# A change to a kernel

A Trainium2 kernel in raw Bass. Each change is traced through the code before it is run; then its result is given, and at the end why.

## The inputs

From the reference program:

~~~python
D_MODEL = 1024
BATCH = 1
SEQ = 256
DEPTH = 1
CHUNK = 64
N_MEM = 256
EPS = 1e-6
SB_HEADS = 8
SB_HEAD_DIM = 64
SB_WIDTH = SB_HEADS * SB_HEAD_DIM
SB_Q_BLOCK = 128
GDN_HEADS = 4
GDN_HEAD_DIM = 128
GDN_WIDTH = GDN_HEADS * GDN_HEAD_DIM
CONV_WIDTH = 4
X_HEADS = 4
X_HEAD_DIM = D_MODEL // X_HEADS
PEER_HEADS = 8
PEER_KEYS = 128
PEER_EXPERTS = PEER_KEYS * PEER_KEYS
PEER_TOPK = 16
PEER_QDIM = 256
PEER_TOKEN_BLOCK = 128
IN_SPLIT_SIZES = (SB_WIDTH, SB_WIDTH, SB_WIDTH, GDN_WIDTH, GDN_WIDTH, GDN_WIDTH, GDN_WIDTH,
                  GDN_HEADS, GDN_HEADS, D_MODEL, D_MODEL)
IN_COLS = 3 * SB_WIDTH + 4 * GDN_WIDTH + 2 * GDN_HEADS + 2 * D_MODEL
DEPTH_2 = 2
D_FF = 2816
NSA_HEADS = 8
NSA_KV_GROUPS = 2
HEAD_DIM = 64
NSA_WIDTH = NSA_HEADS * HEAD_DIM
KV_WIDTH = NSA_KV_GROUPS * HEAD_DIM
CMP_BLOCK = 32
CMP_STRIDE = 16
CMP_HIDDEN = 128
SLC_BLOCK = 64
RATIO = SLC_BLOCK // CMP_STRIDE
SLC_TOP_N = 16
WINDOW = 512
Q_BLOCK = 128
FORCE_BONUS = 1e4
CONV_K = 3
def setup_inputs(seed=0):
    out = dict(first_inputs(seed))
    for name, value in second_inputs(seed + 1).items():
        if name != "x":
            out[name + "_2"] = value
    return out
def setup_inputs(seed=0):
    import zlib
    import numpy as np
    out = dict(_drawn_inputs(seed))
    spreads = {}
    factors = {'g_cross': 3.41,
     'l0_cmp_pe_k_2': 8.0,
     'l1_ffn1_post_g_2': 2.889,
     'l1_w_dec1_2': 8.0,
     'l1_w_dec2_2': 8.0,
     'l1_k_k_2': 2.915,
     'l1_lnx_b_2': 5.228,
     'l1_ffn2_pre_g_2': 3.286,
     'l1_ffn2_post_g_2': 4.484}
    for name, (base, spread) in spreads.items():
        noise = np.random.default_rng([zlib.crc32(name.encode()), seed]).standard_normal(out[name].shape)
        drawn = base * np.exp(spread * noise) if base else spread * noise
        out[name] = __import__('jax').numpy.asarray(drawn.astype(out[name].dtype))
    for name, factor in factors.items():
        out[name] = (out[name] * factor).astype(out[name].dtype)
    return out
~~~

## The kernel

This version passes the check below. Parts that the changes do not touch are left out, as marked.

~~~python
from contextlib import ExitStack
import numpy as np
import concourse.bass as bass
from concourse import mybir
F32 = mybir.dt.float32
F32R = mybir.dt.float32r
U32 = mybir.dt.uint32
ACT = mybir.ActivationFunctionType
ALU = mybir.AluOpType
AX = mybir.AxisListType
P = 128
D = 1024
# ... lines 13 to 20 left out
PEER_HEADS, PEER_KEYS, TOPK = 8, 128, 16
# ... lines 22 to 37 left out
RING = 4
SPLIT = 4
# ... lines 40 to 74 left out
    tiles = {
        "ones": np.ones((P, P)), "identity": s == t, "head_ones": s // 64 == t // 64,
        "upto": s <= t, "neg_suffix": -1.0 * (s >= t), "neg_ones": -np.ones((P, P)),
        "strict": s < t,
        "causal0": np.where(t <= s, t - s, NEG),
        "causal1a": t - (P + s) + 0.0,
# ... lines 81 to 99 left out
class Signals:
    def __init__(self, bank):
        self.bank, self.names = bank, {}
    def __getitem__(self, name):
        if name not in self.names:
            self.names[name] = self.bank[len(self.names)]
# ... lines 106 to 119 left out
class Weights:
    def __init__(self, nc, ctx, dram):
        sb = lambda name, slots, dtype: ctx.enter_context(nc.sbuf_tensor(name, [P, slots, CHUNK], dtype))
        self.raw = sb("weights", RING, F32)
        self.high, self.low = sb("weights_high", SPLIT, F32R), sb("weights_low", SPLIT, F32R)
        self.filled = [ctx.enter_context(nc.semaphore(f"weights_filled{i}")) for i in range(RING)]
# ... lines 126 to 131 left out
        self.whole = range(queries_end - STREAM[queries][1] + SPLIT, queries_end)
# ... lines 133 to 139 left out
    def source(self, c):
        return self.early_places[c - self.early] if self.is_early(c) else self.raw[:, c % RING, :]
    def load_early(self, sp, places):
        self.early_places = places
        for c, place in enumerate(places):
            sp.dma_start(place, self.plan[self.early + c]).then_inc(self.early_filled[c], 16)
    def load_ahead(self, sp, first, count):
        for c in range(self.loaded, min(first + count + SPLIT + RING, len(self.plan))):
            if self.is_early(c):
                continue
            held = c - RING - (EARLY_CHUNKS if self.is_early(c - RING) else 0)
            if held >= 0:
                if held in self.whole:
                    sp.wait_ge(self.used, held + 1)
                else:
                    sp.wait_ge(self.split, self.divided(held))
            sp.dma_start(self.raw[:, c % RING, :], self.plan[c]).then_inc(self.filled[c % RING], 16)
            self.loaded = c + 1
    def wait_filled(self, act, c):
        if self.is_early(c):
            act.wait_ge(self.early_filled[c - self.early], 16)
        else:
            act.wait_ge(self.filled[c % RING], 16 * (c // RING + 1 - (EARLY_CHUNKS // RING if c > self.early else 0)))
    def round_high(self, act, used):
        for c in range(self.n_rounded, min(used + SPLIT, len(self.plan))):
# ... lines 165 to 167 left out
            if c >= SPLIT:
                act.wait_ge(self.used, c - SPLIT + 1)
            act.activation(self.high[:, c % SPLIT, :], self.source(c), ACT.Copy).then_inc(self.rounded, 1)
            self.n_rounded = c + 1
    def split_low(self, v, used):
        for c in range(self.n_split, min(used + SPLIT, len(self.plan))):
# ... lines 174 to 176 left out
            v.tensor_tensor(self.low[:, c % SPLIT, :], self.source(c),
                            self.high[:, c % SPLIT, :].bitcast(F32), ALU.subtract).then_inc(self.split, 1)
            self.n_split = c + 1
    def arrived(self, pe, width=P):
        c = self.taken
        self.taken += 1
        pe.wait_ge(self.split, self.divided(c))
        return Pair(*(part[:, c % SPLIT, :].rearrange("p (k n) -> p k n", n=width)
                      for part in (self.high, self.low)))
# ... lines 186 to 225 left out
        at, _ = COLUMN_AT[name]
# ... lines 227 to 243 left out
def load_and_norm(k, mem):
    S, stale = k.stage()
    with ExitStack() as ctx:
        squares, root = k.sbuf(ctx, "squares", KT, T), k.sbuf(ctx, "root", T)
        table_load = k.sbuf(ctx, "table_load", 1)
        with k.nc.Block() as block:
            @block.sync
            def _(sp):
# ... lines 252 to 254 left out
                k.w.load_ahead(sp, 0, -SPLIT)
# ... lines 256 to 293 left out
def keep_warm(k, pe, n, bank):
    for _ in range(n):
        pe.matmul(k.ps[:, bank, 0:T], k.const("identity"), k.consts[:, 0:2, :].rearrange("p a n -> p (a n)"),
# ... lines 297 to 316 left out
def token_chunk(k, pe, moving, n, width):
    tiles, count = k.w.arrived(pe, width), CHUNK // width
# ... lines 319 to 326 left out
def feature_tiles(k, pe, bank, moving, tiles):
    for t in range(KT):
        last = product(pe, k.ps[:, bank, 0:T], tiles[:, t, :], moving[:, t, :], start=t == 0, stop=t == KT - 1)
    last.then_inc(k.w.used, 1)
def project_residual(k, parts, gain, after, tokens=None, make=None):
    S, stale = k.stage()
    first = k.w.taken + (make.chunks if make else 0)
    base = 4 if make else 0
    with ExitStack() as ctx:
        squares, root = k.sbuf(ctx, "squares", KT, T), k.sbuf(ctx, "root", TB)
        table_load = k.sbuf(ctx, "table_load", 1)
        with k.nc.Block() as block:
            @block.sync
            def _(sp):
# ... lines 341 to 343 left out
                k.w.load_ahead(sp, first, KT - 1)
# ... lines 345 to 362 left out
            def _(pe):
                if make:
                    make.tensor(pe, S)
                    first_three = [k.w.arrived(pe) for _ in range(3)]
                    for t in range(KT):
                        pe.wait_ge(S["parts_ready"], t + 1)
                        for i, tiles in enumerate(first_three):
# ... lines 370 to 373 left out
                for i in range(3 if make else 0, KT):
                    if i >= 4:
                        pe.wait_ge(S["x_ready"], i - 3)
                    feature_tiles(k, pe, base + i % 4, parts, k.w.arrived(pe))
# ... lines 378 to 414 left out
class NsaHeads:
# ... lines 416 to 421 left out
    SCORES_AHEAD, AHEAD, BEHIND, RING = 3, 2, 2, 8
    def __init__(self, k, ctx, m):
        sb = lambda name, *shape: k.sbuf(ctx, name, *shape)
        self.k, self.m = k, m
        self.first = k.w.taken
        self.squares, self.scale = sb("squares", KT, T), sb("inverse_rms", 2, T)
# ... lines 428 to 433 left out
        n = self.N = len(self.items)
        self.p, self.p_t = sb("nsa_probs", self.RING, 2 * T), sb("nsa_probs_t", 4, 4, P)
# ... lines 436 to 448 left out
    def load(self, sp, S):
# ... lines 450 to 455 left out
        k.w.load_ahead(sp, self.first, NSA_CHUNKS)
    def tensor(self, pe, S):
# ... lines 458 to 512 left out
        def transposes(i):
# ... lines 514 to 517 left out
            for b in range(2):
                for c in range(tb + 1):
                    last = pe.transpose(k.ps[:, 4 + i % 2, P * (2 * b + c):P * (2 * b + c) + P],
                                        self.p[:, i % self.RING, T * b + P * c:T * b + P * c + P], k.const("identity"))
# ... lines 522 to 536 left out
        late_parts_tensor(k, pe, front, m["parts"], self.squares, 7)
        for i in range(3, NSA_CHUNKS):
# ... lines 539 to 545 left out
            tiles = k.w.arrived(pe)
            for t in range(KT):
                last = product(pe, k.ps[:, self.ring(i) % 4, 0:T], tiles[:, t, :], m["parts"][:, t, :], start=t == 0,
                               stop=t == KT - 1)
# ... lines 550 to 562 left out
        for i in range(self.N):
            if i + self.SCORES_AHEAD < self.N:
# ... lines 565 to 576 left out
        for i in range(self.N - self.BEHIND, self.N):
            outputs(i)
    def scalar(self, act, S):
        k, m, p, front = self.k, self.m, self.p, Front(S)
        high = m["parts"].high
        def exps(i):
            h, tb, g, j, keys, half, tok = self.at(i)
            act.wait_ge(S["max_ready"], i + 1)
            for b in range(2):
                part = p[:, i % self.RING, T * b:T * b + keys]
# ... lines 587 to 628 left out
        for i in range(self.N):
# ... lines 630 to 636 left out
            if i + self.AHEAD < self.N:
# ... lines 638 to 645 left out
    def vector(self, v, S, own):
        k, m, p, top, total, front = self.k, self.m, self.p, self.top, self.total, Front(S)
        pos, TAPS = m["pos"], CMP_STRIDE
        parts = m["parts"]
        c, c_top, c_total = self.compressed(), self.c_top, self.c_total
        by_key = lambda ap: ap.unsqueeze(2).broadcast_to([P, self.N, N_CMP])
        def biased(i, b):
# ... lines 653 to 655 left out
            if b == 0:
                v.wait_ge(S["scores_ready"], i + 1)
                if i >= self.RING:
                    v.wait_ge(S["transposed"], i - self.RING + 1)
            ins = v.tensor_tensor_reduce(out=p[:, i % self.RING, T * b:T * b + keys], in0=k.ps[:, 6 + i % 2, keys * b:keys * b + keys],
# ... lines 661 to 674 left out
        def gated(i):
            h, tb, g, j, keys, half, tok = self.at(i)
            v.wait_ge(S["inverses"], i + 1)
            for b in range(2):
                part = p[:, i % self.RING, T * b:T * b + keys]
# ... lines 680 to 682 left out
        def compressed_shifted():
            v.wait_ge(S["cmp_scores_ready"], self.N)
# ... lines 685 to 788 left out
        for i in range(self.N):
            ahead = i + self.AHEAD < self.N
# ... lines 791 to 806 left out
class RwkvNorm:
# ... lines 808 to 811 left out
        self.k, self.m, self.parts = k, m, parts
        sb = lambda name, *shape: k.sbuf(ctx, name, *shape)
        self.squares, self.spread = sb("head_squares", KT, T), sb("spread", RW_HEADS, RW_DIM)
# ... lines 815 to 819 left out
    def bank(self, q):
# ... lines 821 to 841 left out
    def scalar(self, act, S):
        k, m, y, norm = self.k, self.m, self.k.xn, self.norm
        for q in range(4):
            pair = slice(2 * q, 2 * q + 2)
            act.wait_ge(S["centred"], q + 1)
            act.activation(self.squares[:, pair, :], self.bank(q), ACT.Square).then_inc(S["head_squares"], 1)
# ... lines 848 to 857 left out
    def vector(self, v, S, own):
# ... lines 859 to 865 left out
        def scaled(q):
            v.wait_ge(S["spread_out"], q + 1)
            for t in (2 * q, 2 * q + 1):
                own.did(v.tensor_scalar(y[:, t, :], self.bank(q)[:, t % 2, :], k.column("l1_lnx_g_2", t), None, ALU.mult))
            own.settle()
            pair = slice(2 * q, 2 * q + 2)
            v.tensor_tensor(y[:, pair, :], y[:, pair, :], self.bank(4 + q), ALU.mult).then_inc(S["scaled"], 1)
# ... lines 873 to 896 left out
def project_late(k, gain, parts, make, banks=(0, 1, 2, 3), sum_bank=4):
    S, stale = k.stage()
    first = k.w.taken + make.chunks
    with ExitStack() as ctx:
        squares, root = k.sbuf(ctx, "squares", KT, T), k.sbuf(ctx, "root", T)
        table_load = k.sbuf(ctx, "table_load", 1)
        with k.nc.Block() as block:
            @block.sync
            def _(sp):
                clear(sp, stale)
                make.load(sp, S)
                k.w.load_ahead(sp, first, KT - 1)
            @block.scalar
            def _(act):
# ... lines 911 to 922 left out
                act.activation(root[:, :], k.ps[:, sum_bank, 0:T], ACT.Sqrt, bias=k.eps(), scale=1.0 / D)\
                   .then_inc(S["root_ready"], 1)
            @block.tensor
            def _(pe):
                make.tensor(pe, S)
                first_three = [k.w.arrived(pe) for _ in range(3)]
                for n, t in enumerate(make.order):
                    pe.wait_ge(S["parts_ready"], make.ready(n))
                    for i, tiles in enumerate(first_three):
# ... lines 932 to 935 left out
                for i in range(3, KT):
                    if i >= 4:
                        pe.wait_ge(S["tile_out"], i - 3)
                    feature_tiles(k, pe, banks[i % 4], parts, k.w.arrived(pe))
                pe.wait_ge(S["most_added"], 1)
                pe.matmul(k.ps[:, sum_bank, 0:T], k.const("ones"), squares[:, 0, :], start=True, stop=False)
                pe.wait_ge(S["squares_ready"], KT)
                pe.matmul(k.ps[:, sum_bank, 0:T], k.const("ones"), squares[:, KT - 1, :], start=False, stop=True)\
# ... lines 944 to 965 left out
def project_in(k, m, mem, mem_parts):
    S, stale = k.stage()
    first = k.w.taken
# ... lines 969 to 979 left out
    with k.nc.Block() as block:
        @block.sync
        def _(sp):
# ... lines 983 to 985 left out
            k.w.load_ahead(sp, first, SPLITS)
            sp.wait_ge(k.consts_loaded, 32)
        @block.tensor
        def _(pe):
            first_three = [k.w.arrived(pe) for _ in range(3)]
            for t in range(KT):
                pe.wait_ge(S["parts_ready"], t + 1)
                for bank, tiles in enumerate(first_three):
                    last = product(pe, k.ps[:, bank, 0:T], tiles[:, t, :], m["parts"][:, t, :], start=t == 0,
# ... lines 995 to 997 left out
            for i in range(3, ALL):
# ... lines 999 to 1018 left out
                feature_tiles(k, pe, ring(i) % 4, m["parts"], k.w.arrived(pe))
# ... lines 1020 to 1096 left out
                v.tensor_tensor(m["parts"].low[:, t, :], k.xn[:, t, :], m["parts"].high[:, t, :].bitcast(F32),
                                ALU.subtract).then_inc(S["parts_ready"], 1)
# ... lines 1099 to 1175 left out
        def _(pool):
            pool.wait_ge(S["mem_squares"], 2)
            for n, width in enumerate((4, 2, 1)):
# ... lines 1179 to 1182 left out
def stick_breaking(k, m):
    S, stale = k.stage()
    H, SEG, SKEW = SB_HEADS, 3 * P, 3
    first = k.w.taken
    with ExitStack() as ctx:
# ... lines 1188 to 1194 left out
        with k.nc.Block() as block:
            @block.sync
            def _(sp):
                clear(sp, stale)
                k.w.load_ahead(sp, first, 0)
# ... lines 1200 to 1294 left out
    first = level - (level - 1) % 2
# ... lines 1296 to 1304 left out
def invert_tensor(k, pe, S, lt, x, u, pc, groups):
# ... lines 1306 to 1323 left out
    for i in range(n):
# ... lines 1325 to 1330 left out
        for h in range(size):
            if level < LEVELS - 1:
                for q, part in enumerate(HALVES):
# ... lines 1334 to 1336 left out
                for q, part in enumerate(HALVES):
# ... lines 1338 to 1350 left out
def clear_updates(k, v, own, size):
    for bank in (1, 4):
        own.did(v.memset(k.ps[:, bank:bank + 2, 0:64 * size], 0.0))
# ... lines 1354 to 1360 left out
def invert_vector(k, v, S, x, u, pc, groups, negative=False):
# ... lines 1362 to 1374 left out
    for i in range(n):
# ... lines 1376 to 1379 left out
        if level < LEVELS - 1:
            for odd, (dst, bank) in enumerate(((x, 1), (u, 2))):
                part = level_columns(dst[:, g, :, :], level, odd)
                src = k.ps[:, 3 * (i % 2) + bank, 0:64 * size].rearrange("p (h n b) -> p h n b", h=size, b=1 << level)
# ... lines 1384 to 1390 left out
def gdn_chunks(k, m):
    S, stale = k.stage()
    H = GDN_HEADS
    q, kk, vv = (lambda h: m["qkv"][:, h, :]), (lambda h: m["qkv"][:, 4 + h, :]), (lambda h: m["qkv"][:, 8 + h, :])
    with ExitStack() as ctx:
# ... lines 1396 to 1411 left out
        with k.nc.Block() as block:
# ... lines 1413 to 1416 left out
            def _(pe):
                def transposes(tb, bank):
                    tok = slice(P * tb, P * tb + P)
                    for h in range(H):
                        cols = slice(P * h, P * h + P)
                        pe.transpose(k.ps[:, bank, cols], kk(h)[:, tok], k.const("identity"))
                        last = pe.transpose(k.ps[:, bank + 1, cols], vv(h)[:, tok], k.const("identity"))
# ... lines 1424 to 1431 left out
                for tb, (bank_k, bank_qk) in enumerate(((2, 3), (4, 5))):
# ... lines 1433 to 1481 left out
            def _(act):
# ... lines 1483 to 1485 left out
                def tokens(tb, bank):
                    act.wait_ge(S["tokens_ready"], tb + 1)
                    for h in range(H):
                        cols = slice(P * h, P * h + P)
                        act.activation(k_beta[:, tb, h, :], k.ps[:, bank, cols], ACT.Copy, scale=edge[:, tb, h:h + 1])
                        act.activation(k_dec[:, tb, h, :], k.ps[:, bank, cols], ACT.Copy, scale=tail[:, tb, h:h + 1])
                        last = act.activation(v_beta[:, tb, h, :], k.ps[:, bank + 1, cols], ACT.Copy,
# ... lines 1493 to 1572 left out
                    v.tensor_tensor(m["parts"].low[:, pair, :], m["o_sb"][:, pair, :], m["parts"].high[:, pair, :].bitcast(F32),
                                    ALU.subtract)
# ... lines 1575 to 1577 left out
class MergedBranches:
    chunks = KT
    def __init__(self, k, ctx, m, merged):
        self.k, self.m, self.merged, self.first = k, m, merged, k.w.taken
        sb, H = (lambda name, *shape: k.sbuf(ctx, name, *shape)), GDN_HEADS
        self.part, self.squares = sb("gated", 2, 2, T), sb("head_squares", H, T)
        self.norm, self.spread, self.select = sb("norms", 2, T), sb("spread", H, P), sb("select", 2 * H - 1)
        self.table_load = sb("table_load", 1)
    def load(self, sp):
        self.k.w.load_ahead(sp, self.first, KT)
    def tensor(self, pe, S):
        k, m, H = self.k, self.m, GDN_HEADS
        def branch(i, tiles, b, t):
            return product(pe, k.ps[:, i % 4, T * b:T * b + T], tiles[:, 4 * b + t, :], m["parts"][:, 4 * b + t, :],
                           start=t == 0, stop=t == 3)
        first_three = [k.w.arrived(pe) for _ in range(3)]
        for i, tiles in enumerate(first_three):
# ... lines 1595 to 1610 left out
        for t in range(4):
            pe.wait_ge(S["gated_low"], t + 1)
            for i, tiles in enumerate(first_three):
# ... lines 1614 to 1616 left out
        for i in range(3, KT):
            if i >= 4:
                pe.wait_ge(S["tile_gated"], i - 3)
            tiles = k.w.arrived(pe)
# ... lines 1621 to 1624 left out
    def vector(self, v, S, own):
        k, m, o, H, merged, first = self.k, self.m, self.m["o_gdn"], GDN_HEADS, self.merged, self.first
        bank = lambda i: k.ps[:, i % 4, :].rearrange("p (b n) -> p b n", b=2)
# ... lines 1628 to 1644 left out
            v.tensor_tensor(m["parts"].low[:, 4 + h, :], o[:, h, :], m["parts"].high[:, 4 + h, :].bitcast(F32),
                            ALU.subtract).then_inc(S["gated_low"], 1)
# ... lines 1647 to 1663 left out
        for i in range(KT):
# ... lines 1665 to 1667 left out
            v.tensor_tensor(self.part[:, i % 2, :, :], gates[:, :, i, :], bank(i), ALU.mult).then_inc(S["tile_gated"], 1)
# ... lines 1669 to 1676 left out
        k, m, o, H, first = self.k, self.m, self.m["o_gdn"], GDN_HEADS, self.first
# ... lines 1678 to 1696 left out
        m = {"parts": parts, "spare": mem, "w_ba": sb("w_ba", KT, 8), "rows": sb("gdn_rows", 8),
             "beta": sb("beta", TB, 4), "decay": sb("decay", 3, TB, 4),
             "z": sb("z_silu", 4, T), "squares": sb("squares_and_outputs", 8, T),
             "gates": sb("gates", 16, T), "qkv": sb("qkv", 12, T)}
# ... lines 1701 to 1715 left out
class CrossHeads:
    chunks = 3 * KT
    VALUES, QUERIES = KT, 2 * KT
    RING = 3
    def __init__(self, k, ctx, q, kk, v_tok, parts, mem_parts):
        self.k, self.q, self.kk, self.v_tok, self.parts, self.mem_parts = k, q, kk, v_tok, parts, mem_parts
        self.first = k.w.taken
        self.table_load = k.sbuf(ctx, "table_load", 1)
        n = self.N = X_HEADS * TB
# ... lines 1725 to 1729 left out
    def scores_bank(self, i):
        return self.k.ps[:, 4 + i % self.RING, 0:T]
    def copies(self, n):
        return n + 1 if n < self.VALUES else n + 1 - KT
    def items_behind(self, n):
        return range(n - self.chunks + self.RING, n - self.chunks + self.RING + 1) if n >= self.chunks - self.RING else ()
    def load(self, sp):
        self.k.w.load_ahead(sp, self.first, self.chunks)
    def tensor(self, pe, S):
        k, q, kk, v_tok = self.k, self.q, self.kk, self.v_tok
        def scores(i):
            h, tb = i // TB, i % TB
            if i >= self.RING:
                pe.wait_ge(S["exps_ready"], i - self.RING + 1)
# ... lines 1744 to 1771 left out
        for n in range(self.chunks):
# ... lines 1773 to 1777 left out
            feature_tiles(k, pe, n % 4, self.mem_parts if n < self.VALUES else self.parts, k.w.arrived(pe))
# ... lines 1779 to 1781 left out
        for h in range(X_HEADS):
            for i in range(TB * h + self.RING, min(TB * h + self.RING + TB, self.N)):
# ... lines 1784 to 1788 left out
    def scalar(self, act, S):
# ... lines 1790 to 1803 left out
        for n in range(self.chunks):
            k.w.round_high(act, self.first + n + 1)
            if n > self.chunks - self.RING:
                exps(n - self.chunks + self.RING - 1)
        exps(self.RING - 1)
        for h in range(X_HEADS):
# ... lines 1810 to 1812 left out
            for i in range(TB * h + self.RING, min(TB * h + self.RING + TB, self.N)):
# ... lines 1814 to 1817 left out
    def vector(self, v, S, own):
# ... lines 1819 to 1835 left out
                                self.parts.high[:, n, :].bitcast(F32), ALU.subtract).then_inc(S["parts_ready"], 1)
        for n, sign in enumerate((1, -1)):
            v.tensor_scalar(by_token[:, n, :], k.token_scale[:, :], sign * X_DIM ** -0.5, None, ALU.mult)\
             .then_inc(S["scales_ready"], 1)
        k.w.split_low(v, self.first)
        for n in range(self.chunks):
            v.wait_ge(k.w.used, self.first + n + 1)
            if n < self.VALUES or n >= self.QUERIES:
                out = self.kk[:, n, :] if n < self.VALUES else self.q[:, n - self.QUERIES, :]
                v.tensor_copy(out, k.ps[:, n % 4, 0:T]).then_inc(S["copied"], 1)
            elif n % 4 == 3:
                half = (n - self.VALUES) // 4
                for tb in range(TB):
                    last = v.tensor_copy(self.v_tok[:, tb, 512 * half:512 * half + 512], k.ps[:, 4 + 2 * half + tb, :])
                last.then_inc(S["values_out"], 1)
            k.w.split_low(v, self.first + n + 1)
            if n == self.QUERIES:
                v.wait_ge(S["scales_ready"], 2)
            if n > self.chunks - self.RING:
                maxima(n - self.chunks + self.RING - 1)
        maxima(self.RING - 1)
        for h in range(X_HEADS):
            if h >= 2:
                lows(h - 2)
            for tb in range(TB):
                probs(TB * h + tb)
            for i in range(TB * h + self.RING, min(TB * h + self.RING + TB, self.N)):
                maxima(i)
        lows(X_HEADS - 2)
        lows(X_HEADS - 1)
def peer(k, parts):
    with ExitStack() as ctx:
        peer_experts(k, ctx, parts)
def top16(v, own, values, spare, top, index, count):
    for i in range(count):
        own.did(v.max(top(i)[:, 0:8], values(i)))
    own.settle()
    for i in range(count):
        own.did(v.max_index(index(i)[:, 0:8], top(i)[:, 0:8], values(i)))
        own.did(v.match_replace(spare(i), top(i)[:, 0:8], values(i), -3e38))
    own.settle()
    for i in range(count):
        own.did(v.max(top(i)[:, 8:16], spare(i)))
    own.settle()
    for i in range(count):
        own.did(v.max_index(index(i)[:, 8:16], top(i)[:, 8:16], spare(i)))
    own.settle()
class Route:
    def __init__(self, k, ctx):
        H, K = PEER_HEADS, TOPK
        sb = lambda name, *shape, dtype=F32: k.sbuf(ctx, name, *shape, dtype=dtype)
        self.key_scores, self.spare = sb("key_scores", H, TB, PEER_KEYS), sb("key_scores_spare", TB, PEER_KEYS)
        self.tops, self.tops_at = sb("top", TB, 2 * H, K), sb("top_at", TB, 2 * H, K, dtype=U32)
        self.iota = k.const("misc")[:, 32:48]
        self.sums, self.sums_spare = sb("pair_sums", K * K), sb("pair_sums_spare", K * K)
        self.best, self.best_at = sb("best", K), sb("best_at", K, dtype=U32)
        self.place, self.place_f = sb("best_place", 2, K, dtype=U32), sb("best_place_f", 2, K)
        self.top_n, self.hot = sb("top_numbers", 2, K), sb("one_hot", 2 * K, K)
        self.key, self.total = sb("key_numbers", 2, K), sb("gate_sum", JOBS, 1)
        self.experts, self.gates = sb("experts", JOBS, K, dtype=U32), sb("expert_gates", JOBS, K)
    def scores(self, n):
        return self.key_scores[:, n % PEER_HEADS, :, :]
def peer_experts(k, ctx, parts):
    S, stale = k.stage()
    first = k.w.taken
    N, K = 2 * PEER_HEADS, TOPK
    SLOTS_ALL = JOBS * K
    EARLY_SLOT = V_RING - EARLY_CHUNKS
    SCORES_AT, FIRST, LAST_AHEAD = 2, 8, 12
    sb = lambda name, *shape, dtype=F32: k.sbuf(ctx, name, *shape, dtype=dtype)
    route = Route(k, ctx)
    q, keys = sb("peer_q", 2, T), sb("subkeys", N, PEER_KEYS)
    diagonal = keys
    totals = k.xn[:, :, :].rearrange("p n d -> p (n d)").rearrange("p (b d) -> p b d", b=TB)
    dots = sb("expert_dots", SLOTS_ALL)
    gelus, weights = sb("expert_gelus", SLOTS_ALL), sb("expert_weights", SLOTS_ALL)
    u_rows, v_rows = sb("u_rows", U_RING, D), sb("v_rows", V_RING, D)
    x_squares = route.key_scores
    block_of = lambda i: (i // K) % TB
    row_of = lambda bank: k.ps[:, bank:bank + 2, :].rearrange("p b n -> p (b n)")
# ... lines 1916 to 1922 stand in the diff
    with k.nc.Block() as block:
        @block.sync
        def _(sp):
            sp.dma_start(keys[:, 0:2, :], k.dram["subkeys"][:, 0:2, :]).then_inc(S["first_keys"], 16)
# ... lines 1927 to 1933 stand in the diff
        @block.tensor
        def _(pe):
            def key_scores(n):
                pe.wait_ge(S["queries_out"], n + 1)
                if n == 0:
                    pe.wait_ge(S["first_keys"], 16)
                if n == 2:
                    pe.wait_ge(S["keys_loaded"], 16)
                for tb in range(TB):
                    last = pe.matmul(score(n, tb), q[:, n % 2, P * tb:P * tb + P], keys[:, n, :], start=True, stop=True)
                last.then_inc(S["scores_ready"], 1)
            def queries(n):
                whole = n >= SPLIT
                tiles = k.w.arrived_whole(pe) if whole else k.w.arrived(pe)
                if n >= 2:
                    pe.wait_ge(S["scores_out"], TB * (n - 1))
                for t in range(KT):
                    if 0 < n < LAST_AHEAD and t == SCORES_AT:
                        key_scores(n - 1)
                    if whole:
                        last = pe.matmul(k.ps[:, n % 2, 0:T], tiles[:, t, :], k.xn[:, t, :], start=t == 0, stop=t == KT - 1)
                    else:
                        last = product(pe, k.ps[:, n % 2, 0:T], tiles[:, t, :], parts[:, t, :],
                                       start=t == 0, stop=t == KT - 1)
                last.then_inc(k.w.used, 1)
            def weighted_row(i):
                tb = block_of(i)
                pe.wait_ge(k.v_ready[i % V_RING], 16 * (i // V_RING + 1))
                pe.wait_ge(S["diagonals"], i + 1)
                for half in range(2):
                    last = pe.matmul(k.ps[:, sum_bank(tb) + half, :], diagonal[:, i % DIAGONALS, :],
                                     v_rows[:, i % V_RING, 512 * half:512 * half + 512],
                                     start=i < TB * K and i % K == 0, stop=i >= SLOTS_ALL - TB * K and i % K == K - 1)
                    if i == SLOTS_ALL - 1 and half == 0:
                        last.then_inc(S["first_half"], 1)
                last.then_inc(S["rows_used"], 1)
            for n in range(LAST_AHEAD):
                queries(n)
                if n == 3:
                    for i in range(4):
                        for t in range(4):
                            last = pe.transpose(k.ps[:, 4 + i, P * t:P * t + P],
                                                k.xn[:, 4 * (i % 2) + t, P * (i // 2):P * (i // 2) + P],
                                                k.const("identity"))
                        last.then_inc(S["transposed"], 1)
            for i in range(K):
                if i in QUERIES_AT:
                    queries(QUERIES_AT[i])
                weighted_row(i)
                if i in SCORES_BEHIND:
                    key_scores(SCORES_BEHIND[i])
            def sum_squares(tb, half):
                pe.wait_ge(S["x_squares"], 2 * tb + half + 1)
                for t in range(4 * half, 4 * half + 4):
                    pe.matmul(k.ps[:, X_SUM, P * tb:P * tb + P], k.const("ones"), x_squares[:, t, tb, :],
                              start=t == 0, stop=t == KT - 1, skip_group_check=tb == 1)
            def total_to_features(tb):
                for half in range(2):
                    pe.wait_ge(S["totals_out"], 2 * tb + half + 1)
                    for t in range(4):
                        at = P * (4 * half + t)
                        last = pe.transpose(k.ps[:, 4 + 2 * tb + half, P * t:P * t + P], totals[:, tb, at:at + P],
                                            k.const("identity"))
                    last.then_inc(S["features_ready"], 1)
            pe.wait_ge(S["scores_out"], TB * N)
            for i in range(K, SLOTS_ALL):
                if i == SLOTS_ALL - K + 6:
                    total_to_features(0)
                if i == SLOTS_ALL - 4:
                    sum_squares(0, 0)
                    sum_squares(0, 1)
                weighted_row(i)
            total_to_features(1)
            sum_squares(1, 0)
        @block.scalar
        def _(act):
            def gate_exps(j):
                act.wait_ge(S["shifted"], j + 1)
                act.activation(route.gates[:, j, :], route.gates[:, j, :], ACT.Exp, accum_out=route.total[:, j, :])\
                   .then_inc(S["gate_exps"], 1)
            def query_out(n):
                act.wait_ge(k.w.used, first + n + 1)
                if n >= 2:
# ... lines 2017 to 2075 left out
            for g in range(K // 2, len(groups)):
# ... lines 2077 to 2085 left out
                if i in ROUND_AT:
                    k.w.round_high(act, first + N - SPLIT + 1 + ROUND_AT.index(i))
# ... lines 2088 to 2111 left out
        def _(v):
# ... lines 2113 to 2176 left out
                h, tb = j // TB, j % TB
                own.did(v.tensor_copy(route.top_n[:, :, :], route.tops_at[:, tb, 2 * h:2 * h + 2, :]))
                own.did(v.tensor_scalar(route.place[:, 0, :], route.best_at[:, :], 4, None,
                                        ALU.logical_shift_right))
                own.did(v.tensor_scalar(route.place[:, 1, :], route.best_at[:, :], K - 1, None, ALU.bitwise_and))
                own.settle()
                own.did(v.tensor_copy(route.place_f[:, :, :], route.place[:, :, :]))
                own.settle()
                hot, places = route.hot[:, :, :], route.place_f[:, :, :].rearrange("p a i -> p (a i)")
                own.did(v.tensor_tensor(hot, places.unsqueeze(2).broadcast_to([P, 2 * K, K]),
                                        over(route.iota, 2 * K), ALU.is_equal))
                own.settle()
                hot4 = hot.rearrange("p (a i) j -> p a i j", a=2)
                own.did(v.tensor_tensor(hot4, hot4, route.top_n[:, :, :].unsqueeze(2).broadcast_to([P, 2, K, K]),
                                        ALU.mult))
                own.settle()
                own.did(v.tensor_reduce(route.key[:, :, :].rearrange("p a i -> p (a i)"), hot, AX.X, ALU.add))
                own.settle()
                own.did(v.scalar_tensor_tensor(route.key[:, 0, :], route.key[:, 0, :], float(PEER_KEYS),
                                               route.key[:, 1, :], ALU.mult, ALU.add))
                own.settle()
                at = 0 if j else FIRST
                v.tensor_copy(route.experts[:, j, at:], route.key[:, 0, at:]).then_inc(S["routed"], 1)
            def gates_of(j):
                v.wait_ge(S["gate_exps"], j + 1)
                own.did(v.reciprocal(route.total[:, j, :], route.total[:, j, :]))
                own.settle()
                v.tensor_scalar(route.gates[:, j, :], route.gates[:, j, :], route.total[:, j, :], None, ALU.mult)\
                 .then_inc(S["gates_ready"], 1)
            def add_features(tb):
                for half in range(2):
                    v.wait_ge(S["features_ready"], 2 * tb + half + 1)
                    part = k.x[:, 4 * half:4 * half + 4, P * tb:P * tb + P]
                    v.tensor_tensor(part, part, four(k.ps[:, 4 + 2 * tb + half, :]), ALU.add)\
                     .then_inc(S["features_added"], 1)
            k.w.split_low(v, first)
            top_keys(0)
            first_keys(1)
            first_experts()
            other_keys(1)
            pairs_of(0)
            shift_of(0)
            experts_of(0)
            top_keys(1, 1, 1)
            v.wait_ge(S["transposed"], 4)
            for i in range(SLOTS_ALL):
                j, s = i // K, i % K
                if i in SPLIT_AT:
                    k.w.split_low(v, first + N - SPLIT + 1 + SPLIT_AT.index(i))
                if i == 1:
                    pairs_of(1)
                    shift_of(1)
                if i == 2:
                    gates_of(0)
                if i == 7:
                    experts_of(1)
                for n in range(2, PEER_HEADS):
                    if i == KEYS_AT[n]:
                        top_keys(n)
                if i == 15:
                    gates_of(1)
                if i == 18:
                    pairs_of(2)
                    shift_of(2)
                if i == 20:
                    experts_of(2)
                if j and s == 12 and j + 1 < JOBS:
                    gates_of(j + 1)
                if j and s == 5 and j + 2 < JOBS:
                    pairs_of(j + 2)
                    shift_of(j + 2)
                if j and s == 9 and j + 2 < JOBS:
                    experts_of(j + 2)
                if s == 13 and j % 2 and PEER_HEADS // 2 <= j // 2 + 2 < PEER_HEADS:
                    keys_of(j // 2 + 2)
                if i == SLOTS_ALL - 7:
                    add_features(0)
                row = u_rows[:, i % U_RING, :]
                v.wait_ge(k.u_ready[i % U_RING], 16 * (i // U_RING + 1))
                v.tensor_tensor_reduce(out=row, in0=row,
# ... lines 2257 to 2265 stand in the diff
            last = pe.matmul(k.ps[:, sum_bank, 0:T], k.const("ones"), squares[:, t, :], start=t == 0, stop=t == KT - 1)
        return last
    for t in range(KT):
        if t in (2, 4, 6):
            sums(t // 2 - 1)
# ... lines 2271 to 2277 stand in the diff
def late_parts_scalar(k, act, S, src, gain, parts, squares):
    for q in range(4):
        act.wait_ge(S["x_ready"], q + 1)
        for t in (2 * q, 2 * q + 1):
            act.activation(parts.high[:, t, :], src[:, t, :], ACT.Copy, scale=k.column(gain, t)).then_inc(S["high_ready"], 1)
        act.activation(squares[:, 2 * q:2 * q + 2, :], src[:, 2 * q:2 * q + 2, :], ACT.Square).then_inc(S["squares_ready"], 1)
def late_parts_vector(k, v, S, src, gain, parts, update):
    update.first(0)
    update.second(0).then_inc(S["x_ready"], 1)
    for q in range(4):
        if q < 3:
            update.first(q + 1)
        for t in (2 * q, 2 * q + 1):
            v.wait_ge(S["high_ready"], t + 1)
            v.scalar_tensor_tensor(parts.low[:, t, :], src[:, t, :], k.column(gain, t), parts.high[:, t, :].bitcast(F32),
                                   ALU.mult, ALU.subtract).then_inc(S["parts_ready"], 1)
        if q < 3:
            update.second(q + 1).then_inc(S["x_ready"], 1)
def ffn(k, name, final=None):
    S, stale = k.stage()
    first = k.w.taken
    pre, post = f"{name}_pre_g_2", f"{name}_post_g_2"
    def up_done(f):
        return first + 2 * (f + 1) + max(f - 1, 0)
    with ExitStack() as ctx:
        sb = lambda name, *shape: k.sbuf(ctx, name, *shape)
        x_parts, h_parts = k.pair(ctx, "moving", KT, T), k.pair(ctx, "hidden", 2, T)
        gate, up, hidden = sb("gate", 2, T), sb("up", 2, T), sb("hidden_full", 2, T)
        squares, scale = sb("squares", KT, T), sb("inverse_rms", 2, T)
        table_load = sb("table_load", 1)
        if final:
            own_scale, last_squares = sb("own_inverse_rms", 2, T), sb("last_squares", 4, P)
        src = k.xn if final else k.x
        acc = k.ps[:, 4:8, :].rearrange("p b (two n) -> p (b two) n", two=2)
        with k.nc.Block() as block:
            @block.sync
            def _(sp):
                clear(sp, stale)
                k.w.load_ahead(sp, first, 3 * FT - 1)
            @block.tensor
            def _(pe):
                def ones_sum(bank, tiles, start, stop):
                    for i in range(tiles.shape[1]):
                        last = pe.matmul(k.ps[:, bank, 0:T], k.const("ones"), tiles[:, i, :], start=start and i == 0,
                                         stop=stop and i == tiles.shape[1] - 1)
                    return last
                def down(f):
                    tiles = k.w.arrived(pe)
                    pe.wait_ge(S["hidden_ready"], f + 1)
                    moving = h_parts[:, f % 2, :]
                    for o in range(KT):
                        for n, (w, m) in enumerate(((tiles.high, moving.high), (tiles.high, moving.low),
                                                    (tiles.low, moving.high))):
                            last = pe.matmul(acc[:, o, :], w[:, o, :], m, start=f == n == 0 and o % 2 == 0,
                                             stop=f == FT - 1 and n == 2, skip_group_check=True)
                        if f == FT - 1 and o in (1, 3, 5):
                            last.then_inc(S["pairs_done"], 1)
                    last.then_inc(k.w.used, 1)
                if final:
                    keep_warm(k, pe, 2, 3)
                    pe.wait_ge(S["last_squares"], 1)
                    for t in range(4):
# ... lines 2340 to 2351 stand in the diff
                pe.wait_ge(S["squares_ready"], 8)
                ones_sum(0, squares[:, 6:8, :], True, False)
                pe.wait_ge(S["most_added"], 1)
                ones_sum(0, squares[:, 0:1, :], False, True).then_inc(S["sum_ready"], 1)
                keep_warm(k, pe, 5, 1)
            @block.scalar
            def _(act):
                if final:
                    act.activation(last_squares[:, :, :], k.x[:, KT - 4:KT, P:T], ACT.Square).then_inc(S["last_squares"], 1)
                late_parts_scalar(k, act, S, src, pre, x_parts, squares)
                if final:
                    act.wait_ge(S["x_summed"], 1)
                    act.activation(own_scale[:, 0, :], k.ps[:, X_SUM, 0:T], ACT.Sqrt, bias=k.eps(), scale=1.0 / D)\
                       .then_inc(S["own_root"], 1)
                k.w.round_high(act, first)
                if final:
                    act.wait_ge(S["mean_ready"], 1)
                    act.activation(scale[:, 0, :], scale[:, 1, :], ACT.Sqrt).then_inc(S["root_ready"], 1)
                else:
                    act.wait_ge(S["sum_ready"], 1)
                    act.activation(scale[:, 0, :], k.ps[:, 4, 0:T], ACT.Sqrt, bias=k.eps(), scale=1.0 / D)\
                       .then_inc(S["root_ready"], 1)
                act.activation(table_load[:, :], k.const("ones")[:, 0:1], ACT.Silu)
                k.w.round_high(act, first + 1)
                for f in range(FT):
                    act.wait_ge(S["gate_scaled"], f + 1)
                    act.activation(gate[:, f % 2, :], gate[:, f % 2, :], ACT.Silu).then_inc(S["gate_ready"], 1)
                    if f == FT - 1:
                        act.activation(table_load[:, :], k.const("ones")[:, 0:1], ACT.Sqrt)
                    k.w.round_high(act, up_done(f + 1) if f + 1 < FT else first + 3 * FT - 1)
                for b in range(4):
                    if b < 3:
                        act.wait_ge(S["pairs_done"], b + 1)
                    else:
                        act.wait_ge(k.w.used, first + 3 * FT)
                    act.activation(squares[:, 2 * b:2 * b + 2, :], acc[:, 2 * b:2 * b + 2, :], ACT.Square)\
                       .then_inc(S["squares_ready"], 1)
                if final:
                    act.wait_ge(S["x_scaled"], 4)
                for t in (6, 7):
                    act.activation(k.xn[:, t, :], acc[:, t, :], ACT.Copy, scale=k.column(post, t))
                act.wait_ge(S["sum_ready"], 2)
                act.activation(scale[:, 0, :], k.ps[:, 0, 0:T], ACT.Sqrt, bias=k.eps(4), scale=4.0 / D)\
                   .then_inc(S["root_ready"], 1)
                for t in (4, 5):
                    act.activation(k.xn[:, t, :], acc[:, t, :], ACT.Copy, scale=k.column(post, t))
            @block.vector
            def _(v):
                own = Steps(v, S["vector_steps"])
                late_parts_vector(k, v, S, src, pre, x_parts, FinalGain(k, v, final) if final else LateBranch(k, v, own))
                if final:
                    v.wait_ge(S["own_root"], 1)
                    own.did(v.tensor_scalar(scale[:, 0, :], k.ps[:, X_SUM, 0:T], EPS / D, EPS * EPS, ALU.mult, ALU.add))
                k.w.split_low(v, first)
                if final:
                    own.settle()
                    v.wait_ge(S["sum_ready"], 1)
                    v.scalar_tensor_tensor(scale[:, 1, :], k.ps[:, 4, 0:T], 1.0 / D, scale[:, 0, :], ALU.mult, ALU.add)\
                     .then_inc(S["mean_ready"], 1)
                v.wait_ge(S["root_ready"], 1)
                own.did(v.reciprocal(scale[:, 1, :], scale[:, 0, :]))
                own.settle()
                for f in range(FT):
                    v.wait_ge(k.w.used, up_done(f) - 1)
                    v.tensor_tensor(gate[:, f % 2, :], k.ps[:, 2 * (f % 2), 0:T], scale[:, 1, :], ALU.mult)\
                     .then_inc(S["gate_scaled"], 1)
                    if f:
                        k.w.split_low(v, up_done(f) - 1)
                    v.wait_ge(k.w.used, up_done(f))
                    own.did(v.tensor_tensor(up[:, f % 2, :], k.ps[:, 2 * (f % 2) + 1, 0:T], scale[:, 1, :], ALU.mult))
                    own.settle()
                    if f == 0:
                        k.w.split_low(v, first + 1)
                    v.wait_ge(S["gate_ready"], f + 1)
                    own.did(v.tensor_tensor(hidden[:, f % 2, :], gate[:, f % 2, :], up[:, f % 2, :], ALU.mult))
                    own.settle()
                    if f >= 2:
                        v.wait_ge(k.w.used, first + 3 * (f - 2) + 5)
                    own.did(v.tensor_copy(h_parts.high[:, f % 2, :], hidden[:, f % 2, :]))
                    own.settle()
# ... lines 2432 to 2437 left out
                    if final and f == 1:
# ... lines 2439 to 2448 left out
                if final:
# ... lines 2450 to 2455 left out
            def _(pool):
                if final:
# ... lines 2458 to 2490 left out
def rwkv_mixer(k):
    with ExitStack() as ctx:
# ... lines 2493 to 2504 left out
        with ExitStack() as late:
            parts = k.pair(late, "moving", KT, T)
            project_late(k, "l1_mix_post_g_2", parts, RwkvNorm(k, late, m, parts), banks=(0, 1, 4, 5), sum_bank=2)
# ... lines 2508 to 2510 left out
def rwkv_project(k, m):
    S, stale = k.stage()
    first = k.w.taken
    RATE = -float(np.exp(-0.5))
    R, K, V, END = 0, KT, 2 * KT, 3 * KT
# ... lines 2516 to 2523 left out
    with ExitStack() as ctx:
# ... lines 2525 to 2537 left out
        squares = down[0][:, :, :].rearrange("p k n -> p (k n)").rearrange("p (i n) -> p i n", i=2)
# ... lines 2539 to 2546 left out
        two = lambda bank: k.ps[:, bank, :].rearrange("p (k n) -> p k n", k=2)
        moving = lambda c: mix[c // KT % 2]
        with k.nc.Block() as block:
            @block.sync
            def _(sp):
                clear(sp, stale)
                for n, name in enumerate(LORAS):
                    sp.dma_start(down[n][:, :, :], k.dram[f"w_{name}1"]).then_inc(S["lora_loaded"], 16)
                    sp.dma_start(up[n], k.dram[f"w_{name}2"]).then_inc(S["lora_loaded"], 16)
                k.w.load_ahead(sp, first, END)
            @block.tensor
            def _(pe):
# ... lines 2559 to 2574 left out
                def chunk_and_up(c, n):
                    tiles = k.w.arrived(pe)
# ... lines 2577 to 2617 left out
                first_three = [k.w.arrived(pe) for _ in range(3)]
                for t in range(KT):
                    pe.wait_ge(S["r_low"], t + 1)
                    for c, tiles in enumerate(first_three):
# ... lines 2622 to 2624 left out
                for c in range(2, END):
                    if c > 2:
# ... lines 2627 to 2633 left out
                        else:
                            feature_tiles(k, pe, c % 3, moving(c), k.w.arrived(pe))
# ... lines 2636 to 2650 left out
                for i, src in enumerate((m["a"], m["k"])):
# ... lines 2652 to 2660 left out
            def _(act):
                for i, name in enumerate(("strict", "upto") * 2 + ("level0",) * 4):
# ... lines 2663 to 2954 left out
def rwkv_chunk(k, m, tb):
    S, stale = k.stage()
# ... lines 2957 to 2966 left out
    with k.nc.Block() as block:
# ... lines 2968 to 3052 left out
        def _(v):
# ... lines 3054 to 3073 left out
            if tb == 0:
                v.wait_ge(S["state_ready"], 1)
                v.wait_ge(S["state_cleared"], 1)
                for q, part in enumerate(HALVES):
# ... lines 3078 to 3081 left out
    S, stale = k.stage()
# ... lines 3083 to 3097 left out
def build(nc, dram):
    with ExitStack() as ctx:
# ... lines 3100 to 3108 left out
        ffn(k, "l0_ffn1", final="g_final")
# ... lines 3110 to 3131 left out
    first = {n: v[0] for n, v in a.items() if v.ndim > 1 and v.shape[0] == 1}
    out = {"x": features(first["x"]), "mem": features(first["mem"]), "consts": const_tiles()}
    columns = []
    for name, tiles in COLUMNS:
# ... lines 3136 to 3199 left out
~~~

## The check

Each version is built for the chip and then run in the instruction-level simulator with its race detector on. The run must end, and the outputs must be finite and agree with the reference within bounds. A version can fail by a data race, a semaphore race, a deadlock, NaN or inf, wrong values, a read of memory that it has not written, or a refusal by the build. The simulator fills memory that was never written with NaN and refuses most reads of bytes that still belong to an earlier tile.

## Change 1, to the kernel above

~~~diff
--- before.py
+++ after.py
@@ -1916,7 +1916,7 @@
     sum_bank = lambda tb: 2 - 2 * tb
     tokens, sums = [row_of(4 + 2 * tb) for tb in range(TB)], [row_of(sum_bank(tb)) for tb in range(TB)]
     KEYS_AT = {0: 0, 1: 0, 2: 3, 3: 5, 4: 10, 5: 12, 6: 14, 7: 16}
-    ROUND_AT, SPLIT_AT = (40, 44, 48, 52), (44, 48, 52, 56)
+    ROUND_AT, SPLIT_AT = (40, 44), (44, 48)
     QUERIES_AT, SCORES_BEHIND = {8: 12, 12: 13, 14: 14, 15: 15}, {0: 11, 8: 12, 12: 13, 14: 14, 15: 15}
     score = lambda n, tb: k.ps[:, n % 2, T + P * tb:T + P * tb + P]
     groups = [(i, i + 1) for i in range(0, SLOTS_ALL - 2, 2)] + [(SLOTS_ALL - 2,), (SLOTS_ALL - 1,)]
@@ -1927,7 +1927,7 @@
             sp.dma_start(keys[:, 2:N, :], k.dram["subkeys"][:, 2:N, :]).then_inc(S["keys_loaded"], 16)
             k.w.load_early(sp, [v_rows[:, EARLY_SLOT + c, :] for c in range(EARLY_CHUNKS)])
             clear(sp, stale)
-            k.w.load_ahead(sp, first, N - RING)
+            k.w.load_ahead(sp, first, N - RING - SPLIT + len(SPLIT_AT))
             last = SLOTS_ALL - 1
             sp.wait_ge(k.v_ready[last % V_RING], 16 * (last // V_RING + 1))
             k.w.load_ahead(sp, first, N)
@@ -2257,9 +2257,9 @@
                                        in1=tokens[block_of(i)], scale=1.0, scalar=0.0, op0=ALU.mult, op1=ALU.add,
                                        accum_out=dots[:, i:i + 1]).then_inc(S["dots"], 1)
             add_features(1)
-def late_parts_tensor(k, pe, S, parts, squares, sum_bank, warm=6):
+def late_parts_tensor(k, pe, S, parts, squares, sum_bank, joint=3, warm=6):
     keep_warm(k, pe, warm, 3)
-    first_three = [k.w.arrived(pe) for _ in range(3)]
+    first_tiles = [k.w.arrived(pe) for _ in range(joint)]
     def sums(q):
         pe.wait_ge(S["squares_ready"], q + 1)
         for t in (2 * q, 2 * q + 1):
@@ -2271,7 +2271,7 @@
         if t == 6:
             sums(3).then_inc(S["sum_ready"], 1)
         pe.wait_ge(S["parts_ready"], t + 1)
-        for bank, tiles in enumerate(first_three):
+        for bank, tiles in enumerate(first_tiles):
             last = product(pe, k.ps[:, bank, 0:T], tiles[:, t, :], parts[:, t, :], start=t == 0, stop=t == KT - 1)
             if t == KT - 1:
                 last.then_inc(k.w.used, 1)
@@ -2340,12 +2340,12 @@
                         last = pe.matmul(k.ps[:, X_SUM, P:T], k.const("ones"), last_squares[:, t, :], start=False,
                                          stop=t == 3, skip_group_check=True)
                     last.then_inc(S["x_summed"], 1)
-                late_parts_tensor(k, pe, S, x_parts, squares, 4, warm=0 if final else 6)
+                late_parts_tensor(k, pe, S, x_parts, squares, 4, joint=2 if final else 3, warm=0 if final else 6)
                 for f in range(1, FT):
                     if f >= 2:
                         pe.wait_ge(S["hidden_ready"], f - 1)
                     for b in range(2):
-                        if f > 1 or b:
+                        if f > 1 or b or final:
                             feature_tiles(k, pe, 2 * (f % 2) + b, x_parts, k.w.arrived(pe))
                     down(f - 1)
                 down(FT - 1)
~~~

### Trace

1. The hunks in order.
 - Hunk 1: `ROUND_AT, SPLIT_AT` in `peer_experts` shrink from four entries to two. This touches the number of `round_high` and `split_low` calls in the expert loop, the tiles `high` and `low`, and the semaphores `rounded` and `split`.
 - Hunk 2: the first late `k.w.load_ahead` in the peer sync block goes from count `N - RING` to `N - RING - SPLIT + len(SPLIT_AT)`. It touches `raw` and `filled`. The later `k.w.load_ahead(sp, first, N)` is context and keeps its count.
 - Hunk 3: `late_parts_tensor` gains `joint=3`, and `first_tiles` takes `joint` chunks.
 - Hunk 4: the product loop runs over `first_tiles`, so banks 0 to `joint - 1`.
 - Hunk 5: the final ffn passes `joint=2`, and the loop `if f > 1 or b or final` takes gate 1 separately. This touches bank 2 and `used`.

2. Hunk 1, chunk numbers. `N = 2 * PEER_HEADS` = 16 and `SPLIT` = 4. Let F be `first` of the peer stage. The call is `k.w.split_low(v, first + N - SPLIT + 1 + SPLIT_AT.index(i))`, with argument F+13+index. The loop inside is `range(self.n_split, min(used + SPLIT, len(self.plan)))`, so the end is F+17+index.
 - Before: i = 44, 48, 52, 56 gave ends F+17 to F+20, so F+16 to F+19 were split, the first four chunks of the next stage.
 - After: i = 44 splits F+16, i = 48 splits F+17, and nothing later in the printed expert loop splits anything. After the loop only `add_features(1)` remains.
 - `round_high` is matched: i = 40 and 44 round F+16 and F+17.
 The other printed call in the block is `k.w.split_low(v, first)`, whose end is F+4. Inside peer, the last chunk split is therefore F+17.

3. Hunk 2, the first `load_ahead`. The end is `first + count + SPLIT + RING`. The count is now 16-4-4+2 = 10, so the end is F+18, where it was F+20. Chunk F+17 has `held` at F+13 or earlier, which depends on `is_early`. Is that wait met? `self.whole` is `range(queries_end - STREAM[queries][1] + SPLIT, queries_end)`, and `queries(n)` uses `arrived_whole` for n >= 4, so F+4 to F+15 are whole. The wait is then on `used`, which the query matmuls raise by `last.then_inc(k.w.used, 1)`. This call closes.

4. The unchanged call that follows it, `k.w.load_ahead(sp, first, N)`, has end F+16+4+4 = F+24. It starts at `self.loaded` = F+18.
 - c = F+18: c-RING = F+14, a query chunk, whole if not early; if early, `held` lies further back. The wait is on `used`, at most F+15, and is met.
 - c = F+19: likewise.
 - c = F+20: `held` = F+16, past `queries_end`, so not whole. `sp.wait_ge(self.split, self.divided(held))` waits for the split of F+16, which i = 44 supplies.
 - c = F+21: `held` = F+17, supplied at i = 48.
 - c = F+22: `held` = F+18. The wait is for the split of F+18.
 - c = F+23: `held` = F+19.
 Who splits F+18 and F+19 now? Step 2 shows that peer's printed code does not. Could F+18 be early? Early chunks sit in `v_rows` slots that this stage's own value rows use afterwards, and F+18 is loaded here into `raw`, so no.

5. The body of `divided` is left out. It must order a split chunk among the split chunks, because `arrived` waits `self.split` for `self.divided(c)` before reading the low part. A value already satisfied at F+17 would make that wait useless for F+18. The shortfall is two chunks by c = F+23, so one more or less does not rescue it. `len(self.plan)` does not cap the range either: `ffn` itself plans 3 × 22 chunks after the queries.

6. The next split of F+18 is in `ffn`, called with `final="g_final"`: `k.w.split_low(v, first)` with the new `first` G = F+16, whose end is G+4 = F+20. That stands after `late_parts_vector` and the wait on `own_root`, in the vector body of the next `nc.Block()`. Can the vector queue get there while the sync queue is still in peer's block?
 The code after a block relies on the blocks being separated. In `ffn`, the scalar body begins with `act.activation(last_squares[:, :, :], k.x[:, KT - 4:KT, P:T], ACT.Square)` and no wait, though peer's `add_features(1)` on the vector engine writes exactly those features and tokens. The stage's SBUF tensors are also reallocated from an `ExitStack` that peer has left, and `clear(sp, stale)` clears a previous stage's semaphores with no printed wait. The Trainium skill's big-picture page says the engines are independent processors that meet only through semaphores, so each of these needs the block's end to join all engines.
 With that join, sync cannot leave peer until it passes the wait for F+18, and vector cannot enter `ffn` until sync leaves. The two wait on each other.

7. Is the cycle dependent on timing? The wait at c = F+22 is always issued, because the Python range is fixed at build time, and no printed peer instruction can raise `split` far enough. Every schedule stops there. Before the change the call needed F+16 to F+19, exactly the four splits that `SPLIT_AT` gave.

8. Hunks 3 to 5. With `joint=2`, PE takes G and G+1, gate 0 and up 0, into banks 0 and 1. At f = 1, b = 0, `final` makes `feature_tiles` take G+2 into bank 2*(1 % 2)+0 = 2, the bank the joint form used for it. b = 1 takes G+3 into bank 3, then `down(0)` takes G+4. The order of chunks and the count of `used` agree with `up_done(0)` = G+2 and `up_done(1)` = G+4. `keep_warm` writes bank 3 only before that, on the same engine, and with `warm=0` not at all from this helper. No stray bank appears.

9. Would the later rounding hold? `k.w.round_high(act, first)` in `ffn` rounds G+2 and G+3 and waits `used` at most G (c = G+3 gives G+3-4+1). All query chunks are used by then, so that closes. PE does not need G+2 until after `late_parts_tensor`, whose inputs come from `late_parts_scalar` and vector, ahead of the new round and split. For callers using the default `joint=3` nothing changes.

10. Weighing. The ffn side of the change is consistent. The peer sync block is not: the first load was shortened to match two splits, while the second load still runs to F+24 and asks for splits of F+18 and F+19, which have moved beyond the block's end. That hang is certain on every schedule and is met before `ffn` begins. The only unseen support is the block's closing join, which the unguarded read of `k.x` makes very likely. The forecast is a deadlock, with the sync queue held on `split` at the end of the peer stage.

Verdict before the run: it deadlocks (chance of passing: 6 in 100).

### Result

The version deadlocked.

~~~text
DeadlockException: Deadlock detected!
simulate(): machine quiescent with 5 timeline(s) still parked — deadlock:
  Core 0: ACT waits for PL, PL waits for ACT.
  Core 0: ACT is stuck at I-11637 (EventSemaphore, just before kernel.py:2360): barrier_Pool_Activation_PE_DVE_SP_release (Sem97) is 0 and must be >= 1. PL I-11646 (EventSemaphore, just before kernel.py:2461) would add 4, but comes 1 instruction after I-11645, where PL is stuck; 10 more instructions would add to it.
  Core 0: PL is stuck at I-11645 (EventSemaphore, just before kernel.py:2461): barrier_Pool_Activation_PE_DVE_SP_gather (Sem96) is 3 and must be >= 4. ACT I-14275 (Drain, just before kernel.py:2282) would add 1, but comes 188 instructions after I-11637, where ACT is stuck; 40 more instructions would add to it.
  Core 0: PE is stuck at I-11639 (EventSemaphore, just before kernel.py:296): barrier_Pool_Activation_PE_DVE_SP_release (Sem97) is 0 and must be >= 1. PL I-11646 (EventSemaphore, just before kernel.py:2461) would add 4, but comes 1 instruction after I-11645, where PL is stuck; 10 more instructions would add to it.
  Core 0: SP is stuck at I-5239 (DMACopy, kernel.py:156): weights_split (Sem239) is 98 and must be >= 99. DVE I-13846 (TensorTensor, kernel.py:177) would add 1, but comes 19 instructions after I-11641, where DVE is stuck; 325 more instructions would add to it.
  ... the rest is left out
~~~

## Why change 1 failed

Another version passed the same check. Against the failing version:

~~~diff
--- before.py
+++ after.py
@@ -1930,7 +1930,7 @@
             k.w.load_ahead(sp, first, N - RING - SPLIT + len(SPLIT_AT))
             last = SLOTS_ALL - 1
             sp.wait_ge(k.v_ready[last % V_RING], 16 * (last // V_RING + 1))
-            k.w.load_ahead(sp, first, N)
+            k.w.load_ahead(sp, first, N - SPLIT + len(SPLIT_AT))
         @block.tensor
         def _(pe):
             def key_scores(n):
~~~

The weights stage hands over inconsistently across a block boundary. With F the peer stage's `first`, `ROUND_AT, SPLIT_AT = (40, 44), (44, 48)` leaves `split_low` ending at F+18, so F+16 and F+17 are split inside peer and F+18 and F+19 are not. The closing `k.w.load_ahead(sp, first, N)` still ends at 16+4+4, F+24. For chunk F+22 `held` is F+18, and `sp.wait_ge(self.split, self.divided(held))` asks for its split. The message shows this: SP at the `weights_split` DMA with 98, needing 99.

The 99th increment is a vector instruction in `ffn`, behind the closing barrier of peer's block. That barrier's gather stands at 3 of 4, so SP is the likely missing arrival. The other engines cannot leave until SP arrives, and SP cannot arrive until the vector engine leaves.

The repaired count `N - SPLIT + len(SPLIT_AT)` is 14, ending at F+22. The last `held` is F+17, which is split at i = 48, and `ffn`'s own `load_ahead` fetches F+22 onward once the barrier is past. This cures the cycle. The rule comes from the code and the message. Per the debugging page, an unsatisfiable set of semaphore waits is a cause of kernel hangs, so a chip would hang too (not run).

The trace in hindsight. The forecast was right. Steps 2 and 4 decided it: splits end at F+17, and the load of F+22 waits on F+18. The counts recompute, and 98 against 99 fits.

Step 6 has one false detail, without effect: `add_features(1)` writes "exactly those features and tokens". It loops over both halves and writes all eight feature tiles, while `last_squares` reads the last four.

Step 6's block join was inferred; the barrier semaphores now confirm it. Step 5 guessed at `divided`, whose body is left out, and took 22 for the unprinted `FT`; the message settles the first as far as F+18 goes. Step 3's `whole` range rests on the left-out `STREAM`. Step 10 is wrong to call the block's join the only unseen support, since the bodies of `divided` and `is_early` and the table `STREAM` are left out too; the outcome does not change. Step 8's ffn hunks stay in the passing version, which passes with them.

To carry over. When a change moves some of the steps that free a ring's slots past a block's closing barrier, recompute the end of every prefetch call in that block, including unchanged ones, and check that the last chunk's wait is met by a step still inside the block.
